# A change to a kernel

A Trainium2 kernel in raw Bass. Each change is traced through the code before it is run; then its result is given, and at the end why.

## The inputs

From the reference program:

~~~python
D_MODEL = 1024
BATCH = 1
SEQ = 512
DEPTH = 2
DEC_BATCH = 8
DEC_SEQ = 1
PAST_LEN = 4096
PAGE_SIZE = 128
N_EVEN = (DEPTH + 1) // 2
N_ODD = DEPTH // 2
POOL_WINDOWS = (2, 4, 8, 16)
POOL_GROUPS = len(POOL_WINDOWS)
POOL_WIDTH = D_MODEL // 2
POOL_GW = POOL_WIDTH // POOL_GROUPS
POOL_BUF = max(POOL_WINDOWS) - 1
MLSTM_HEADS = 4
MLSTM_WIDTH = D_MODEL // 2
MLSTM_HEAD_DIM = MLSTM_WIDTH // MLSTM_HEADS
MLSTM_CHUNK = 128
MIX_WIDTH = POOL_WIDTH + MLSTM_WIDTH
IN_AB = POOL_WIDTH + 4 * MLSTM_WIDTH + 2 * MLSTM_HEADS
S5_GROUP_WIDTH = 16
S5_GROUPS = D_MODEL // S5_GROUP_WIDTH
S5_STATE = 64
S5_CHUNK = 128
S5_DT_MIN = 1e-3
S5_DT_MAX = 1e-1
MOE_GROUPS = 4
MOE_EXPERTS_PER_GROUP = 8
MOE_EXPERTS = MOE_GROUPS * MOE_EXPERTS_PER_GROUP
MOE_TOP_K = 2
MOE_HIDDEN = 256
RMS_EPS = 1e-6
kernel_name = 'hybrid_pool_mlstm_s5_hmoe_step'
~~~

The reference program's inputs, by name, type and shape:

~~~text
x_prompt: float32 [1, 512, 1024]
x_sample: float32 [8, 1, 1024]
state_pool: float32 [1, 8, 15, 512]
state_mlstm_c: float32 [1, 8, 4, 128, 128]
state_mlstm_n: float32 [1, 8, 4, 128]
state_mlstm_m: float32 [1, 8, 4]
state_s5_re: float32 [1, 8, 64, 64]
state_s5_im: float32 [1, 8, 64, 64]
norm_mix: float32 [2, 1024]
norm_ffn: float32 [2, 1024]
norm_final: float32 [1024]
w_in_ab: float32 [1, 1024, 2568]
b_gates: float32 [1, 8]
pool_w: float32 [1, 4, 128, 128]
pool_scale: float32 [1, 512]
w_out_ab: float32 [1, 1024, 1024]
s5_lam_re: float32 [1, 64, 64]
s5_lam_im: float32 [1, 64, 64]
s5_log_step: float32 [1, 64]
s5_b_re: float32 [1, 64, 64, 16]
s5_b_im: float32 [1, 64, 64, 16]
s5_c_re: float32 [1, 64, 16, 64]
s5_c_im: float32 [1, 64, 16, 64]
s5_d: float32 [1, 1024]
w_glu: float32 [1, 1024, 2048]
moe_w_group: float32 [2, 1024, 4]
moe_b_group: float32 [2, 4]
moe_w_expert: float32 [2, 1024, 32]
moe_b_expert: float32 [2, 32]
moe_w_gate: float32 [2, 32, 1024, 256]
moe_w_up: float32 [2, 32, 1024, 256]
moe_w_down: float32 [2, 32, 256, 1024]
~~~

## The kernel

This version passes the check below. Parts that the changes do not touch are left out, as marked.

~~~python
from contextlib import ExitStack
from math import pi
import numpy as np
import concourse.bass as bass
from concourse import mybir
F32 = mybir.dt.float32
I32 = mybir.dt.int32
ALU = mybir.AluOpType
ACT = mybir.ActivationFunctionType
AX = mybir.AxisListType.X
P = 128
D = 1024
# ... lines 13 to 29 left out
E = 32
# ... lines 31 to 42 left out
for _name, _n in [("ident", P), ("before", P), ("ones", P), ("causal", P), ("window", 4 * NS),
# ... lines 44 to 48 left out
def constants():
# ... lines 50 to 54 left out
    put("ident", np.eye(P, dtype=np.float32))
# ... lines 56 to 79 left out
X_AT = 0
CONST_AT = X_AT + 5 * D
GB_AT = CONST_AT + CONSTS + CONSTS % 2
# ... lines 83 to 85 left out
ARENA = 207 * 256
class PsumRing:
    def __init__(self, jobs, full, freed):
        self.jobs, self.full, self.freed = jobs, full, freed
        self.at = {name: n for n, (name, _) in enumerate(jobs)}
        assert len(self.at) == len(jobs)
        seen, self.count = {}, []
        for _, eng in jobs:
            seen[eng] = seen.get(eng, 0) + 1
            self.count.append(seen[eng])
    def slot(self, *name):
        return self.at[name] % 4
    def wait_free(self, pe, *name):
        n = self.at[name]
        if n >= 4:
            self.wait_emptied(pe, *self.jobs[n - 4][0])
    def wait_full(self, eng, *name):
        eng.wait_ge(self.full, self.at[name] + 1)
    def wait_emptied(self, eng, *name):
        n = self.at[name]
        eng.wait_ge(self.freed[self.jobs[n][1]], self.count[n])
# ... lines 107 to 114 left out
def jobs_of_kernel():
# ... lines 116 to 132 left out
    j += [(("k", 0), "act"), (("k", 1), "act"), (("us",), "dve"), (("u", 0), "act"), (("u", 1), "act"), (("zs", 0), "dve")]
    for q in range(1, 4):
        j += [(("u", q + 1), "act"), (("zs", q), "dve")]
    j += [(("u", q), "act") for q in (5, 6, 7)] + [(("zs", q), "dve") for q in (4, 5, 6)]
    j += [(("zs", 7), "dve")] + [(("y", q), "act") for q in range(4)] + [(("yT", 0), "act"), (("yT", 1), "act")]
# ... lines 138 to 142 left out
def bass_hybrid_step(nc, T):
    ctx = ExitStack()
    with ctx:
        sems = {}
        def sem(name):
            if name not in sems:
                sems[name] = ctx.enter_context(nc.semaphore(name))
            return sems[name]
        arena = ctx.enter_context(nc.sbuf_tensor("arena", [P, ARENA], F32))
# ... lines 152 to 156 left out
        ps = ctx.enter_context(nc.psum_tensor("ps", [P, 8, 512], F32))
        def place(at, *shape, parts=P, base=0):
            n = int(np.prod(shape))
            assert at + n <= ARENA
            a = arena[base:base + parts, at:at + n]
# ... lines 162 to 168 left out
        def const(name, parts=P):
            at, n = CONST[name]
            return arena[0:parts, CONST_AT + at:CONST_AT + at + n]
# ... lines 172 to 177 left out
        ident, before, ones, causal = const("ident"), const("before"), const("ones"), const("causal")
# ... lines 179 to 196 left out
        OH, PRE, both = small(5, E), small(5, E), small(E)
# ... lines 198 to 200 left out
        LISTS = arena[:, LIST_AT:small_at[0]]
# ... lines 202 to 206 left out
        vs, us, sos = small(H, NS), small(H, NS), small(H, NS)
# ... lines 208 to 216 left out
        def slot(*name):
            s = ring.slot(*name)
            return ps[:, 2 * s:2 * s + 2, :]
        def slot_flat(*name):
            return slot(*name).rearrange("p b n -> p (b n)")
        ring = PsumRing(jobs_of_kernel(), sem("psum_full"),
                        {"dve": sem("psum_emptied_by_dve"), "act": sem("psum_emptied_by_act")})
# ... lines 224 to 379 left out
        SMALL_ROLE, ROWS_ROLE = 2, 3
        def role(l, n):
            s = ring.slot(*ROLES[l][n])
            return ps[:, 2 * s:2 * s + 2, :]
        def main_slot(l, k):
            return role(l, k % 2)
        def pos_slot(l, k):
            if k < 3:
                return role(l, SMALL_ROLE)[:, 1, E * k:E * k + E]
            return main_slot(l, 1)[:, k - 3, 0:E]
        def list_slot(l, b):
            return role(l, ROWS_ROLE)[:, b, 0:E]
        def total_slot(l):
            return role(l, SMALL_ROLE)[:, 0, P:P + E]
# ... lines 394 to 397 left out
        def _(sp):
            def load(dst, src, name):
                sp.dma_start(dst, src).then_inc(sem(name), 16)
            for i in range(TILES):
                load(X[:, i, :], every_fourth(T["x_prompt"], i), f"tile_in_{i}")
                if i == 0:
                    load(GB, T["norms"][0], "norm_in")
                    load(place(CONST_AT, CONSTS), T["const"], "consts")
# ... lines 406 to 455 left out
            sp.dma_start(T["pool_us"], us).then_inc(sem("stored"), 16)
# ... lines 457 to 480 left out
            def load_gate_up(l, e, i, s):
                sp.dma_start(WGU[l][i][s], T["w_gu"][l][bass.ds(e, 1)].rearrange("e p k n -> p (e k) n")
                             ).then_inc(sem(f"wgu_in_{l}_{i}_{s}"), 16)
            def load_down(l, p, i, b):
                sp.dma_start(WD[l][i][b], T["w_down"][l][b][bass.ds(p, 1)].rearrange("j p k n -> p (j k) n")
                             ).then_inc(sem(f"wd_in_{l}_{i if l else b}"), 16)
# ... lines 487 to 556 left out
            ring.wait_full(sp, "zs", 1)
# ... lines 558 to 560 left out
            ring.wait_full(sp, "zs", 7)
# ... lines 562 to 580 left out
            sp.wait_ge(sem("routed"), routed(1, "main", 4))
            for s in range(2):
                load_gate_up(1, 4 + s, 2, s)
            sp.wait_ge(sem("routed"), routed(1, "lg", 4))
# ... lines 585 to 598 left out
        def _(pe):
            def full(mm):
                mm.then_inc(ring.full, 1)
            def transposes(name, pieces):
                ring.wait_free(pe, *name)
                for out, in_ in pieces:
                    k = in_.shape[0]
                    mm = pe.transpose(out, in_, ident[0:k, 0:k])
# ... lines 607 to 734 left out
            def sample_product(o, x, w_of):
                for k0 in range(0, KC, 4):
                    for b in range(2):
                        for q in range(4):
                            kc = k0 + q
                            mm = pe.matmul(o[32 * q:32 * q + NS, b, :], x[:, kc, SEQ:NT],
                                           w_of(kc)[:, b * 512:(b + 1) * 512], start=k0 == 0, stop=k0 == KC - 4)
                return mm
            def router(l, x, tokens_of, w, w_ready):
                emitted = [0]
                def done(mm, *job):
                    assert ROUTED[emitted[0]] == job
                    emitted[0] += 1
                    mm.then_inc(sem("routed"), 1)
                def first_use(n):
                    ring.wait_emptied(pe, *ROLES[l][n])
                def main(k, *between):
                    if k < 2:
                        first_use(k)
                    else:
                        pe.wait_ge(sem("x_tile"), 10 * l + k - 1)
                    o = main_slot(l, k)
                    i = ORDER[k]
                    if i == TILES:
                        if l == 0:
                            pe.wait_ge(sem("mlstm_parts"), 4)
                        done(sample_product(o, x, lambda kc: w[:, kc]), "main", k)
                        return
                    for q in range(4):
                        b, k0 = (q // 2, 4 * (q % 2)) if k else (q % 2, 4 * (q // 2))
                        if k == 0:
                            w_ready(q)
                        for kc in range(k0, k0 + 4):
                            mm = pe.matmul(o[:, b, :], tokens_of(kc, i), w[:, kc, b * 512:(b + 1) * 512],
                                           start=kc == 0, stop=kc == KC - 1)
                        if q < len(between):
                            for what, kk in between[q]:
                                what(kk)
                    done(mm, "main", k)
                def transpose(k):
                    i = ORDER[k]
                    n = ROWS[i]
                    if k == 0:
                        first_use(ROWS_ROLE)
                    else:
                        pe.wait_ge(sem("tr_copied"), 5 * l + k)
                    pe.wait_ge(sem("x_tile"), 10 * l + k + 1)
                    o = role(l, ROWS_ROLE)
                    for kc in range(KC):
                        mm = pe.transpose(o[:, kc // 4, (kc % 4) * P:(kc % 4) * P + n], X[0:n, i, kc * P:(kc + 1) * P],
                                          ident[0:n, 0:n])
                    done(mm, "tr", k)
                def logits(k):
                    n = ROWS[ORDER[k]]
                    if k == 0:
                        first_use(SMALL_ROLE)
                    else:
                        pe.wait_ge(sem("lg_read"), 5 * l + k)
                    pe.wait_ge(sem("tr_copied"), 5 * l + k + 1)
                    o = role(l, SMALL_ROLE)
                    for kc in range(KC):
                        mm = pe.matmul(o[0:n, 0, 0:36], HTB[l][k % 2][:, kc, 0:n], WR[l][:, kc], start=kc == 0,
                                       stop=kc == KC - 1)
                    done(mm, "lg", k)
                def position(k):
                    t = ORDER[k]
                    n = ROWS[t]
                    pe.wait_ge(sem("chosen"), 5 * l + k + 1)
                    if k in (1, 2):
                        pe.wait_ge(sem("ranked"), 5 * l + 1)
                    o = pos_slot(l, k)[0:n]
                    mm = pe.matmul(o, before[0:n, 0:n], OH[0:n, t], start=True, stop=k == 0)
                    if k:
                        mm = pe.matmul(o, ones[:, 0:n], PRE[:, k] if k > 1 else OH[:, ORDER[0]], start=False, stop=True)
                    if k != 1:
                        done(mm, "pos", k)
                def list_part(b, k):
                    t = ORDER[k]
                    n = ROWS[t]
                    for j in range(2):
# ... lines 815 to 841 stand in the diff
                mm = list_part(0, 4)
                mm.then_inc(sem(f"list_done_{l}"), 1)
                pe.wait_ge(sem("lg_read"), 5 * l + 5)
                done(pe.matmul(total_slot(l), ones, both, start=True, stop=True), "total", 0)
                for b in range(2):
                    pe.wait_ge(sem("first_copied"), 2 * l + b + 1)
                    transpose_tokens(l, 0, b)
                pe.wait_ge(sem("weighted"), l + 1)
                for k in range(5):
                    mm = list_part(1, k)
                mm.then_inc(sem(f"list_done_{l}"), 1)
            def transpose_tokens(l, half, b):
                for q in range(4):
                    kc = 4 * b + q
                    mm = pe.transpose(ps[:, b, q * P:(q + 1) * P], XG[l][half][:, kc * P:(kc + 1) * P], ident)
                mm.then_inc(sem(f"xt_done_{l}"), 1)
            def experts(l):
                def turns(r):
                    if not isinstance(r, int):
                        pe.wait_ge(sem(f"lists_{l}"), 3 * r + 1)
                        for b, what in enumerate((ids, ohw)):
                            for q in range(10):
                                mm = pe.matmul(ps[:, b, 0:E], OHR_AGAIN[l][q], what[:, q % 5, q // 5], start=q == 0,
                                               stop=q == 9)
                            mm.then_inc(sem(f"list_done_{l}"), 1)
                    if isinstance(r, int):
                        pe.wait_ge(sem("most_ready"), l + 1)
                    else:
                        pe.wait_ge(sem(f"lists_{l}"), 3 * r + 3)
                    pe.sem_inc(sem("marks"), 1)
                    def tokens(p, half, b):
                        pe.wait_ge(sem(f"xg_in_{l}_{half}"), 8 * (p - half) + 128 * r + 16 * half)
                        transpose_tokens(l, half, b)
                    def hidden(p, s):
                        pe.wait_ge(sem(f"act_ready_{l}"), 2 * p + E * r + s + 3)
                        pe.transpose(ps[:, 4 + s, 0:P], ACTB[l][s], ident).then_inc(sem(f"at_done_{l}"), 1)
                    def loads(i):
                        return -(-(EP - i) // SLOTS[l])
                    def down(p, i, lap):
                        pe.wait_ge(sem(f"at_ready_{l}"), 2 * p + E * r + 2)
                        pe.wait_ge(sem(f"y_ready_{l}"), 2 * p + E * r + 2)
                        for b in range(2):
                            if l == 0:
                                pe.wait_ge(sem(f"wd_in_{l}_{b}"), 16 * lap + 256 * r + 16)
                            elif b == 0:
                                pe.wait_ge(sem(f"wd_in_{l}_{i}"), 32 * lap + 32 * loads(i) * r + 32)
                            for f in range(2):
                                for s in range(2):
                                    mm = pe.matmul(ps[CAP * s:CAP * s + CAP, 6 + b, :], AT[l][s][:, CAP * f:CAP * f + CAP],
                                                   WD[l][i][b][:, 2 * s + f], start=f == 0, stop=f == 1)
                            mm.then_inc(sem(f"down_done_{l}"), 1)
                    def pair(p, half, i, lap, follows=True):
                        for s in range(2):
                            pe.wait_ge(sem(f"wgu_in_{l}_{i}_{s}"), 16 * lap + 16 * loads(i) * r + 16)
                            pe.wait_ge(sem(f"xt_ready_{l}"), 2 * p + E * r + 2)
                            for kc in range(KC):
                                for f in range(2):
                                    mm = pe.matmul(ps[CAP * f:CAP * f + CAP, 2 + s, 0:256],
                                                   XT[l][:, kc, CAP * s:CAP * s + CAP],
                                                   WGU[l][i][s][:, kc, 256 * f:256 * f + 256],
                                                   start=kc == 0, stop=kc == KC - 1)
                            mm.then_inc(sem(f"gu_done_{l}"), 1)
                        if isinstance(r, int) and not follows:
                            pe.wait_ge(sem("picks_made"), l + 1)
                            for t in range(5):
                                mm = pe.transpose(pick_slot(t), PICK[l][:, t], ident)
                            mm.then_inc(sem("picks_by_pe"), 1)
                        for s in range(2):
                            hidden(p, s)
                            if follows:
                                tokens(p + 1, 1 - half, s)
                        down(p, i, lap)
                        if l == 0 and isinstance(r, int):
                            pe.wait_ge(sem("v_ready"), p + 1)
                            pe.wait_ge(sem("m_copied"), p + 1)
                            for j in range(2):
                                for ri in range(2):
                                    mm = pe.transpose(ps[:, 4 + j, P * (1 + ri):P * (2 + ri)],
                                                      (VR, VI)[ri][half][:, j].rearrange("p l c -> p (l c)"),
                                                      ident)
# ... lines 922 to 926 left out
                        with pe.Fori(0, EP // 2 - 1) as k:
                            for half in range(2):
                                pair(2 * k + half, half, 0, 2 * k + half)
                        if isinstance(r, int):
                            pe.wait_ge(sem("most_ready"), l + 1)
                            most_rows = pe.value_load(most[0:1, l:l + 1], min_val=0, max_val=NT)
                        pair(EP - 2, 0, 0, EP - 2)
                        pair(EP - 1, 1, 0, EP - 1, follows=False)
                    else:
                        with pe.Fori(0, 2) as k:
                            for q in range(6):
                                pair(6 * k + q, q % 2, q % 3, 2 * k + q // 3)
                        if isinstance(r, int):
                            pe.wait_ge(sem("most_ready"), l + 1)
                            most_rows = pe.value_load(most[0:1, l:l + 1], min_val=0, max_val=NT)
                        for p in range(12, EP):
                            pair(p, p % 2, p % 3, p // 3, follows=p < EP - 1)
                    if isinstance(r, int):
                        order = combined_order(l)
                        def stored(k):
                            t = order[k]
                            pe.wait_ge(sem(f"tile_in_{t}"), 32 * l + 48)
                            m = ROWS[t]
                            for b in range(2):
                                pe.matmul(last_slot(k)[0:m, b, :], ident[0:m, 0:m],
                                          YG[l][t][1][0:m, 512 * b:512 * b + 512], start=True, stop=False)
                        def picked(k):
                            t = order[k]
                            m = ROWS[t]
                            for b in range(2):
                                mm = pe.matmul(last_slot(k)[0:m, b, :], PICK[l][:, t, 0:m], YL[l][:, b], start=False, stop=True)
                            mm.then_inc(sem("picks_by_pe"), 1)
                        pe.wait_ge(sem("picks_by_act"), 2 * l + 1)
                        stored(0)
                        pe.wait_ge(sem(f"y_ready_{l}"), E + 2)
                        pe.wait_ge(sem("picks_by_act"), 2 * l + 2)
                        picked(0)
                        for k in range(1, 5):
                            if k == 3 and l == 0:
                                pe.wait_ge(sem("m_copied"), 17)
                            if k == 4:
                                pe.wait_ge(sem(f"combined_{l}"), 1)
                            stored(k)
                            picked(k)
                        return most_rows
                    pe.wait_ge(sem(f"y_ready_{l}"), E * r + E + 2)
                def drained():
                    pe.wait_ge(sem(f"combined_{l}"), 5)
                    if l == 0:
                        pe.wait_ge(sem("m_copied"), 17)
                    pe.wait_ge(sem(f"y_ready_{l}"), E + 2)
                n = turns(0)
                with pe.If(n > CAP):
                    drained()
                    with pe.Fori(1, ROUNDS) as r:
                        with pe.If(n > r * CAP):
                            turns(r)
                    if l == 0:
                        pe.wait_ge(sem("pad_ready"), 2)
                drained()
            def mixed_ready(q):
                if q == 0:
                    for g in range(4):
                        ring.wait_emptied(pe, "pw", g)
                elif q == 1:
                    heads(3)
                elif q == 2:
                    ring.wait_emptied(pe, "hT", TILES - 1)
            router(0, MIX, lambda kc, i: MIX[:, kc, i * P:(i + 1) * P], WOUT, mixed_ready)
            experts(0)
            pe.wait_ge(sem("bd_ready"), 2)
            def tap_products(n):
                ring.wait_free(pe, "k", n)
                o = slot("k", n)[:, 0, :]
                for pb in range(4):
                    for pq in range(4):
                        pr = 16 * n + 4 * pb + pq
                        out = o[32 * pq:32 * pq + 32, pb * P:(pb + 1) * P]
                        pe.matmul(out, BD[0][:, pr], GR[:, pr, 0:L], start=True, stop=False)
                        mm = pe.matmul(out, BD[1][:, pr], GI[:, pr, 0:L], start=False, stop=True)
                full(mm)
            for n in range(2):
                tap_products(n)
            pe.wait_ge(sem("pad_ready"), 1)
            o = slot("us")
            rows_of_pad = PAD.rearrange("p g c -> p (g c)")
            transposes(("us",), [(o[:, n // 8, (n % 8) * XSROWS:(n % 8 + 1) * XSROWS], rows_of_pad[:, n * P:(n + 1) * P])
                                 for n in range(GU // 4)])
            pe.wait_ge(sem("h_2"), 5)
            rows_of_tiles = HX.rearrange("p g i c -> p (g i c)")
            def in_chunks(q):
# ... lines 1018 to 1028 stand in the diff
                        for g2 in range(2):
                            mm = pe.matmul(o[64 * g2:64 * g2 + 64, ri, j * SC:(j + 1) * SC],
                                           M[:, pr, ri, 64 * g2:64 * g2 + 64], U[:, 2 * pr + g2, 0:SC],
                                           start=True, stop=True)
                full(mm)
            def outs_of(pr):
                return [slot("y", pr // 4)[0:SC, b, pr % 4 * P:(pr % 4 + 1) * P] for b in range(2)]
            def from_inputs(pr, start=True):
                for b, out in enumerate(outs_of(pr)):
                    pe.matmul(out, U[:, 2 * pr + b, NS:UC], taps_of_group(pr, b), start=start, stop=False,
                              skip_group_check=True)
            def from_states(pr):
                for h_, g_ in ((HR, GR), (HI, GI)):
                    for b, out in enumerate(outs_of(pr)):
                        half = slice(64 * b, 64 * b + 64)
                        mm = pe.matmul(out, h_[half, pr], g_[half, pr, 1:L + 1], start=False, stop=h_ is HI,
                                       skip_group_check=True)
                return mm
            def wait_states(q):
                if q in (0, 4, 6):
                    pe.wait_ge(sem("states_in"), (1, 3, 4)[q // 3])
                if q == 0:
                    pe.wait_ge(sem("ends_ready"), 1)
            def turned(kc):
                ring.wait_emptied(pe, "y", kc)
                o = slot("yT", kc)
                at = (kc % 4) * P
                transposes(("yT", kc), [(o[:, l // 4, (l % 4) * SC:(l % 4 + 1) * SC],
                                         YK[kc // 4][0:SC, l, at:at + P]) for l in range(L)])
            in_chunks(0)
            in_chunks(1)
            driven(0)
            for q in range(1, 4):
                in_chunks(q + 1)
                driven(q)
            for q in (5, 6, 7):
                in_chunks(q)
            for q in (4, 5, 6):
                driven(q)
            driven(7)
            pe.wait_ge(sem("taps_in_0"), 16 * L)
            ring.wait_emptied(pe, "us")
            for q in range(4):
                ring.wait_free(pe, "y", q)
                for j in range(4):
                    from_inputs(4 * q + j, start=j == 0)
            for q in range(4):
                wait_states(q)
                for j in range(4):
                    mm = from_states(4 * q + j)
                full(mm)
            turned(0)
            turned(1)
            pe.wait_ge(sem("taps_in_1"), 16 * L)
            for q in range(4, 8):
                ring.wait_free(pe, "y", q)
                wait_states(q)
                for j in range(4):
                    from_inputs(4 * q + j)
                    mm = from_states(4 * q + j)
                full(mm)
                turned(q - 2)
            turned(6)
            def w_of(kc):
                return WGL_HALVES[kc // 4][:, kc % 4]
            def glu(i, kcs=range(KC)):
                o = slot("gl", 0, i)
                n = ROWS[i]
                if kcs[0] == 0:
                    ring.wait_free(pe, "gl", 0, i)
                if i == TILES:
                    full(sample_product(o, YT, w_of))
                    return
                for kc in kcs:
                    if i == 0:
                        ring.wait_emptied(pe, "yT", kc)
                    if i == 0 and kc % 4 == 0:
                        pe.wait_ge(sem(f"w_in_{kc // 4}"), 16 * 5 + 16)
                    for b in range(2):
                        mm = pe.matmul(o[0:n, b, :], YT[:, kc, i * P:i * P + n],
# ... lines 1109 to 1160 left out
        def _(act):
# ... lines 1162 to 1197 left out
            for n in range(4):
# ... lines 1199 to 1205 left out
                give(act, a.copy(us[:, n], src[:, 1, 2 * P:2 * P + NS]), "z", n)
# ... lines 1207 to 1259 left out
            def router(l, gate):
                n = 2 * l + 1
                def squares(k):
                    act.wait_ge(sem("x_tile"), 10 * l + k + 1)
# ... lines 1264 to 1266 left out
                def turned(k):
                    act.wait_ge(sem("routed"), routed(l, "tr", k))
                    m = ROWS[ORDER[k]]
                    a.copy(HTB[l][k % 2][:, :, 0:m],
                           role(l, ROWS_ROLE).rearrange("p b (k n) -> p (b k) n", n=P)[:, :, 0:m]
# ... lines 1272 to 1300 left out
                if l:
                    step(a.activation(warm, ident[:, 0:1], ACT.Sigmoid))
                gate(4)
                if l:
                    step(a.activation(warm, ident[:, 0:1], ACT.Sqrt))
# ... lines 1306 to 1311 left out
                for b in range(2):
                    act.wait_ge(sem("first_rows"), 2 * l + b + 1)
                    a.copy(XG[l][0][:, 512 * b:512 * b + 512], main_slot(l, 0)[:, b, :]).then_inc(sem("first_copied"), 1)
            def experts(l):
                def turns(r):
                    if isinstance(r, int):
                        step(a.activation(warm, ident[:, 0:1], ACT.Silu))
# ... lines 1319 to 1343 left out
                step(a.activation(warm, ident[:, 0:1], ACT.Sqrt))
# ... lines 1345 to 1408 left out
            ring.wait_full(act, "zs", 7)
# ... lines 1410 to 1432 left out
            def gate(ch, k):
# ... lines 1434 to 1440 left out
                elif ch:
                    act.wait_ge(sem("routed"), routed(1, "main", k))
                    src = main_slot(1, k)[:, 1, :]
# ... lines 1444 to 1452 left out
        def _(dve):
# ... lines 1454 to 1457 left out
                ins.then_inc(sem("dve_steps"), 1)
                dve.wait_ge(sem("dve_steps"), chain[0])
# ... lines 1460 to 1465 left out
            for l in range(2):
                for name in ("act_ready", "y_ready"):
                    dve.sem_inc(sem(f"{name}_{l}"), 2)
# ... lines 1469 to 1526 left out
            for g_ in range(4):
                w = 2.0 ** -(g_ + 1)
                tt(sos[:, g_], slot_flat("ws")[:, g_ * NS:(g_ + 1) * NS], us[:, g_], ALU.add)
                ins = v.scalar_tensor_tensor(DT[:, g_, SEQ:NT], sos[:, g_], w, us[:, g_], ALU.mult, ALU.subtract)
# ... lines 1531 to 1647 left out
            def choose(l, k):
# ... lines 1649 to 1651 left out
                dve.wait_ge(sem("routed"), routed(l, "lg", k))
                v.scalar_tensor_tensor(LG[0:n, t], role(l, SMALL_ROLE)[0:n, 0, 0:36], rstd[0:n, one], BR[l][0:n],
# ... lines 1654 to 1675 left out
            def rank(l, k):
                t = ORDER[k]
                n = ROWS[t]
                dve.wait_ge(sem("routed"), routed(l, "pos", max(k, 2) if k else 0))
# ... lines 1680 to 1682 left out
                v.tensor_scalar(OHR[l][5 + t][0:n], const("iota")[0:n], RK[0:n, 1, t:t + 1], None, ALU.is_equal
                                ).then_inc(sem("ranked"), 1)
                dve.wait_ge(sem("ranked"), 5 * l + k + 1)
# ... lines 1686 to 1692 left out
            def mixed(k):
                i = ORDER[k]
                dve.wait_ge(sem("routed"), routed(0, "main", k))
                n = ROWS[i]
                if i == TILES:
                    ins = sum_parts(X[0:n, i, :].rearrange("p (b n) -> p b n", b=2), False, main_slot(0, k))
                else:
                    ins = v.tensor_tensor(X[0:n, i, :], X[0:n, i, :],
                                          main_slot(0, k).rearrange("p b n -> p (b n)"), ALU.add)
                ins.then_inc(sem("x_tile"), 1)
                dve.wait_ge(sem("x_tile"), k + 1)
# ... lines 1704 to 1717 left out
            def router(l, produce):
# ... lines 1719 to 1751 left out
                dve.wait_ge(sem("first_held"), 5 * l + 4)
                first_slots(step, v, l, 4).then_inc(sem("first_held"), 1)
# ... lines 1754 to 1766 left out
                dve.wait_ge(sem("routed"), routed(l, "total", 0))
# ... lines 1768 to 1792 left out
            def experts(l):
                def lists_again(r):
# ... lines 1795 to 1815 left out
                    held, _ = rows_of_lists(l, ps[:, 0, 0:E], nstep)
# ... lines 1817 to 1823 left out
                def turns(r):
                    if not isinstance(r, int):
                        lists_again(r)
                    def pair(p, k, half, follows, last=False):
# ... lines 1828 to 1843 left out
                        else:
                            if not (isinstance(k, int) and isinstance(r, int) and k + r == 0):
# ... lines 1846 to 1848 left out
                                dve.wait_ge(sem(f"y_out_{l}_{half}"), gone)
# ... lines 1850 to 1943 left out
                dve.sem_inc(sem("x_tile"), 5)
            router(0, mixed)
            experts(0)
            take(dve, "us")
            dve.wait_ge(sem("u_cleared"), 1)
            src = slot("us")[:, :, 0:8 * XSROWS].rearrange("p b (n k) -> p b n k", k=XSROWS)
# ... lines 1950 to 1957 left out
            give(dve, ins, "us")
            dve.wait_ge(sem("turns_in_0"), 16)
            def rotated(q):
                half, at = q // 4, 4 * (q % 4)
                take(dve, "zs", q)
                z = slot("zs", q)[:, :, 0:4 * SC].rearrange("p r (j n) -> p r j n", j=4)
# ... lines 1964 to 1969 left out
                give(dve, v.tensor_copy(SZ[:, :, 4 * q:4 * q + 4], z[:, :, :, 0:NS]), "zs", q)
# ... lines 1971 to 1979 left out
            def states(half, first, count):
                prs = slice(PAIRS // 2 * half + first, PAIRS // 2 * half + first + count)
                x, y, tc, ts_ = (a_[:, first:first + count] for a_ in (RRI[half][:, 0], RRI[half][:, 1],
# ... lines 1983 to 2009 left out
            def gated(ch, k):
# ... lines 2011 to 2013 left out
                if ch:
                    dve.wait_ge(sem("routed"), routed(1, "main", k))
                    o = main_slot(1, k)
# ... lines 2017 to 2038 left out
                if ch:
                    ins.then_inc(sem("x_tile"), 1)
                    dve.wait_ge(sem("x_tile"), 10 + k + 1)
# ... lines 2042 to 2048 left out
        def _(pool):
# ... lines 2050 to 2089 left out
            for _ in range(3):
# ... lines 2091 to 2134 left out
            def experts(l):
                pool.wait_ge(sem("x_tile"), 10 * l + 5)
                for k in range(4):
                    pool.wait_ge(sem("ranked"), 5 * l + k + 1)
                    first_slots(step, g_, l, k).then_inc(sem("first_held"), 1)
                    pool.wait_ge(sem("first_held"), 5 * l + k + 1)
# ... lines 2141 to 2164 left out
                def turns(r):
                    pool.wait_ge(sem(f"lists_{l}"), 3 * r + 2)
                    pool.sem_inc(sem("marks"), 1)
                    def gather(p, half):
# ... lines 2169 to 2175 left out
                        g_.indirect_dma_start(out=XG[l][half], out_offset=None, in_=hd,
                                              in_offset=bass.IndirectOffsetOnAxis(ap=now, axis=0),
                                              bounds_check=NT - 1, oob_is_err=False
                                              ).then_inc(sem(f"xg_in_{l}_{half}"), 16)
                    def scatter(p, half):
# ... lines 2181 to 2186 left out
                        g_.indirect_dma_start(out=yd[l], out_offset=bass.IndirectOffsetOnAxis(ap=now, axis=0),
                                              in_=YE[l][half], in_offset=None,
                                              bounds_check=2 * NT - 1, oob_is_err=False
                                              ).then_inc(sem(f"y_out_{l}_{half}"), 16)
# ... lines 2191 to 2219 left out
                    if not isinstance(r, int):
                        scatter(EP - 1, 1)
                        for s in range(2):
                            pool.wait_ge(sem(f"y_out_{l}_{s}"), 128 * r + 128 - 16 * s)
# ... lines 2224 to 2291 left out
            ring.wait_emptied(pool, "zs", 7)
# ... lines 2293 to 2301 left out
def kernel(**inputs):
# ... lines 2303 to 2357 left out
    us = o["pool_us"].transpose(2, 1, 0).reshape(NS, 1, 512)
    cn = o["cn_p"].transpose(1, 2, 0)
    return (o["y"][None, :SEQ], o["y"][SEQ:, None],
            o["pool_p"].transpose(2, 1, 0).reshape(1, 1, 15, 512), cn[None, None, :, :P], cn[None, None, :, P],
            o["m_p"][:, 0][None, None], ungroup(o["s5_p"][:, 0])[None, None], ungroup(o["s5_p"][:, 1])[None, None],
            np.concatenate([o["pool_s"], us], axis=1)[None],
            o["c_s"].transpose(1, 0, 2).reshape(1, NS, H, P, P), o["n_s"].reshape(1, NS, H, P), o["m_s"][None],
            ungroup(o["s5_sr"]).transpose(2, 0, 1)[None], ungroup(o["s5_si"]).transpose(2, 0, 1)[None])
~~~

## The check

Each version is built for the chip and then run in the instruction-level simulator with its race detector on. The run must end, and the outputs must be finite and agree with the reference within bounds. A version can fail by a data race, a semaphore race, a deadlock, NaN or inf, wrong values, a read of memory that it has not written, or a refusal by the build. The simulator fills memory that was never written with NaN and refuses most reads of bytes that still belong to an earlier tile.

## Change 1, to the kernel above

~~~diff
--- before.py
+++ after.py
@@ -815,27 +815,34 @@
                         mm = pe.matmul(list_slot(l, b), OHR[l][5 * j + t][0:n], (ids, ohw)[b][0:n, t, j],
                                        start=k + j == 0, stop=k == 4 and j == 1)
                     return mm
+                def busy(count):
+                    for _ in range(count):
+                        pe.matmul(role(l, SMALL_ROLE)[:, 1, P:4 * P], ident, arena[:, CONST_AT:CONST_AT + 3 * P],
+                                  start=True, stop=True)
                 main(0)
                 main(1, [(transpose, 0)], [(logits, 0)])
                 main(2, [(transpose, 1)], [(logits, 1)], [(position, 0)])
                 main(3)
                 main(4, [(transpose, 2)], [(logits, 2), (transpose, 3)], [(logits, 3), (position, 1), (position, 2)])
+                busy(5)
                 transpose(4)
                 position(3)
+                busy(4)
                 logits(4)
-                for k in range(4):
-                    pe.wait_ge(sem("ranked"), 5 * l + k + 1)
-                    list_part(0, k)
-                position(4)
                 def first_rows(k, b):
                     t = ORDER[k]
                     n = ROWS[t]
                     return pe.matmul(main_slot(l, 0)[:, b, :], HELD[l][0:n, k], X[0:n, t, 512 * b:512 * b + 512],
                                      start=k == 0, stop=k == 4)
-                pe.wait_ge(sem("first_held"), 5 * l + 4)
                 for k in range(4):
+                    pe.wait_ge(sem("ranked"), 5 * l + k + 1)
+                    list_part(0, k)
+                for k in range(4):
+                    pe.wait_ge(sem("first_held"), 5 * l + k + 1)
                     for b in range(2):
                         first_rows(k, b)
+                    if k == 1:
+                        position(4)
                 pe.wait_ge(sem("first_held"), 5 * l + 5)
                 for b in range(2):
                     first_rows(4, b).then_inc(sem("first_rows"), 1)
@@ -1018,11 +1025,13 @@
                 transposes(("u", q), [(slot("u", q)[:, 0, j * P:(j + 1) * P],
                                        rows_of_tiles[:, (4 * q + j) * P:(4 * q + j + 1) * P]) for j in range(4)])
             def driven(q):
+                ring.wait_free(pe, "zs", q)
+                o = slot("zs", q)
                 if q == 0:
+                    for _ in range(8):
+                        pe.matmul(o[:, 0, 0:3 * P], ident, arena[:, CONST_AT:CONST_AT + 3 * P], start=True, stop=True)
                     pe.wait_ge(sem("us_ahead"), 1)
-                ring.wait_free(pe, "zs", q)
                 ring.wait_emptied(pe, "u", q)
-                o = slot("zs", q)
                 for j in range(4):
                     pr = 4 * q + j
                     for ri in range(2):
~~~

### Trace

1. The hunks, in order.
 - Hunk 1a defines `busy(count)`. It issues matmuls into `role(l, SMALL_ROLE)[:, 1, P:4 * P]`, which is the second bank of that slot, columns 128 to 511, all 128 partitions. The operands are `ident` and 384 columns from `CONST_AT`.
 - Hunk 1b calls `busy(5)` after `main(4, ...)` and `busy(4)` between `position(3)` and `logits(4)`.
 - Hunk 1c defines `first_rows` earlier and keeps the `ranked` / `list_part` loop. It replaces the single wait `first_held >= 5*l + 4` by a wait per `k`, and moves `position(4)` behind `first_rows(1, 1)`.
 - Hunk 2, in `driven(q)`, moves `wait_free` and `o` up. For `q == 0` it adds eight matmuls into `o[:, 0, 0:3 * P]` ahead of the wait on `us_ahead`.

2. Operands of `busy`. `ident`, `before` and `ones` are the first three constants, P columns each as the name list prints them, so 384 columns from `CONST_AT` are loaded by `load(place(CONST_AT, CONSTS), T["const"], "consts")`. The same stretch already feeds PE in `transpose` (`ident`) and `position` (`before`, `ones`). The output is 384 fp32 in one bank. Legal, and nothing unwritten is read.

3. Does `start=True` in `busy` damage other results in that bank? The bank holds `pos_slot(l, k)` for k < 3: `role(l, SMALL_ROLE)[:, 1, E * k:E * k + E]`, columns 0 to 95. The Trainium skill's PSUM page says that a first matmul clears written bits over the whole 2 KiB bank, not data. The groups of `position(0)`, `(1)` and `(2)` all end with `stop` before `busy(5)`, since TensorE runs matmuls in program order. No later matmul adds to columns 0 to 95. The values stay.

4. Who reads that bank while `busy` writes it? DVE's `rank(l, k)` begins with `dve.wait_ge(sem("routed"), routed(l, "pos", max(k, 2) if k else 0))`. For k = 1 and k = 2 it therefore starts only after `position(2)` has finished. The lines 1680 to 1682 that consume the position are left out, but the wait on "pos" and the write of `RK` that feeds `OHR` leave `pos_slot` as the thing waited for; GpSimd cannot read PSUM.

5. Does PE wait for those reads before `busy(5)`? `position(1)` and `position(2)` run in the third `between` of `main(4)`, after q = 2. What follows on PE is the q = 3 part: four `kc` trips writing `main_slot(l, 0)` with no wait, because `w_ready(q)` is called only for k = 0. Then `done(mm, "main", 4)`, and at once `busy(5)`. `busy` has no wait.
 The last waits before it are those of `position(2)`: `chosen >= 5*l + 3` and `ranked >= 5*l + 1`. With l = 0 these are 3 and 1. `ranked >= 1` covers only `rank(0, 0)`. The reads of `rank(0, 1)` and `rank(0, 2)` cannot have begun, since they need the increment from `position(2)` itself. So each can still be pending when `busy(5)` begins, after four more matmuls. No semaphore chain leads from either read to `busy(5)`.

6. Do disjoint columns save it? DVE reads columns 32 to 95, PE writes 128 to 511, same bank and same partitions. The Trainium skill's PSUM page states that TensorE writing and VectorE reading one bank and quadrant at once is a collision even at disjoint columns, and gives the rule to guard by bank.
 The code itself follows this. `if k in (1, 2): pe.wait_ge(sem("ranked"), 5 * l + 1)` holds `position(1)`, which writes columns 32 to 63, until DVE is done with columns 0 to 31. Likewise `pe.wait_ge(sem("lg_read"), 5 * l + 5)` stands ahead of `total_slot`, columns 128 to 159, although the logits occupy 0 to 35. The four q = 3 matmuls give no order. The suspicion is followed to a finding: an unordered bank conflict, for l = 0 and again for l = 1.

7. `busy(4)`. Ahead of it come `transpose(4)` (waits on `tr_copied >= 5*l + 4` and `x_tile >= 10*l + 5`) and `position(3)` (wait on `chosen >= 5*l + 4`). Whether DVE's `rank(1)` and `rank(2)` come before the fourth `chosen` is decided in lines 1719 to 1751, left out. The printed waits include none on `ranked >= 5*l + 3`, so this call stays open. It does not alter step 6.

8. The moved `position(4)`. It writes `main_slot(l, 1)[:, 1, 0:E]`. `position(3)` uses bank 0 of that slot, so `rank(l, 3)` reads another bank. `first_rows` writes `main_slot(l, 0)`, a different slot, so the open groups there keep their bits. The emission order tested by `assert ROUTED[emitted[0]] == job` is unchanged: "lg" 4, "pos" 4, "total".
 Can it deadlock? Before `position(4)`, PE now waits on `first_held` 1 and 2 (l = 0). Pool gives those after `x_tile >= 5` and `ranked >= 1, 2`. `rank(1)` needs only "pos" 2. None of them needs "pos" 4, so the order closes.

9. The per-k waits on `first_held`. Pool increments one at a time and waits for its own increment, so value k + 1 means `HELD` column k is written. Does the earlier start overtake the reader of `main(4)` in `main_slot(l, 0)`? Pool's `experts` opens with `pool.wait_ge(sem("x_tile"), 10 * l + 5)`, so even `first_held` = 1 follows DVE's fifth tile. That closes. The list groups in `list_slot(l, 0)` sit in the `ROWS_ROLE` slot, whose last copy `logits(4)` awaited through `tr_copied >= 5*l + 5`.

10. `driven(0)`. The jobs run k0, k1, us, u0, u1, zs0, so four places before ("zs", 0) stands ("k", 1), and `wait_free` awaits act's emptying of it before the dummy matmuls. DVE and ACT touch ("zs", 0) only after `full`, which comes after the real products. Those use `start=True`, so dummy values in their columns are overwritten. The waits on `us_ahead` and on "u" 0 still precede the reads of `U`. Swapping two waits on PE adds no cycle that the printed lines show.

11. Weighing. `driven`, the `first_held` split and the move of `position(4)` all hold. `busy(5)` writes the bank from which DVE takes positions 1 and 2, and no semaphore separates them. The missing order is certain on every schedule; an actual overlap in time depends on DVE's progress, which leaves a detector that looks only at real overlap some room to pass. The forecast is a race over PSUM, met first in the router of layer 0, with values otherwise intact.

Verdict before the run: it fails with a data race (chance of passing: 27 in 100).

### Result

The version failed with a data race.

~~~text
PsumBankConflict: PSUM bank conflict (core 0): DVE READ(ps) and the earlier PE WRITE(ps) both use PSUM bank 3, partitions 0-31, and nothing orders them: the earlier instruction is PE instruction #696 and engine DVE is only synchronized with PE instructions through #679.
Prior Instruction I-1555 :  PE Matmult out=[dt.float32@ps_set+1664:[[4096, 128], [1, 384]]] in=[dt.float32@arena_set+5120:[[52992, 128], [1, 384]], dt.float32@arena_set+5120:[[52992, 128], [1, 128]]] start_tensor_calc=True stop_tensor_calc=True tile_size=(128, 128) tile_position=(0, 0) 
Current Instruction I-6406 : DVE TensorTensor wait:S[routed]>=14 out=[dt.float32@arena_set+9508:[[52992, 128], [1, 64]]] in=[dt.float32@arena_set+9188:[[52992, 128], [1, 64]], dt.float32@ps_set+1568:[[4096, 128], [0, 2], [1, 32]]] op=AluOpType.mult  update:S[dve_steps]++1
~~~

## Trying a fix

PE's write at 1664 is column 128 of bank 3, the output of `busy`; DVE's read at 1568 is column 32, position 1, under `routed` 14. The target bank must have no pending reader, in both `busy` calls.

~~~diff
--- before.py
+++ after.py
@@ -818,5 +818,5 @@
                 def busy(count):
                     for _ in range(count):
-                        pe.matmul(role(l, SMALL_ROLE)[:, 1, P:4 * P], ident, arena[:, CONST_AT:CONST_AT + 3 * P],
+                        pe.matmul(main_slot(l, 1)[:, 1, P:4 * P], ident, arena[:, CONST_AT:CONST_AT + 3 * P],
                                   start=True, stop=True)
                 main(0)
~~~

Before `busy(5)`, `transpose(3)` has awaited `x_tile` 10*l + 4, which follows the reads of `main(3)`. Until `position(4)`, no result lands in bank 1 of `main_slot(l, 1)`; `position(3)` uses bank 0, and `position(4)` starts afresh. No wait is added, so no new deadlock arises. The remaining risk is a reader of `main(3)` in a left-out line that `x_tile` does not cover, or a second fault in the moved waits; both look small. Chance of passing: 88 in 100.

The patched version passed the check.

The run confirms that `main_slot(l, 1)[:, 1, P:4 * P]` is a safe target for both `busy` calls in the simulator; the patched version was not run on a chip. The patch cures the fault: the fillers no longer write the bank that DVE reads, no wait is added, and every filler matmul stays. The `first_held` split, the moved `position(4)` and the `driven(0)` fillers passed together, none tested alone.

## Why change 1 failed

The deciding rule is in the Trainium skill's PSUM page and the message alike: two engines on one bank and quadrant must be ordered, even at disjoint columns. Before the change, within a layer's router only positions 0 to 2 were written in that bank. `position(1)` waited on `ranked`, and nothing in the router wrote there after `position(2)`. By that page an overlap on a chip raises `PSUM_COLLISION` and can spoil the read; whether these two overlap there was not tried.

The trace in hindsight. Steps 4 to 6 found the bank and DVE's reads of it.

Step 7 rested on left-out lines and left `busy(4)` open. The message's numbers settle it: #679 is the last matmul of `main(4)`, and then come the five of `busy(5)`, the eight of `transpose(4)` and the two of `position(3)`, so #696 is the second matmul of `busy(4)`; the patched version moves both calls at once. The checker objects to missing order, so the room that step 11 left to a detector of real overlaps did not apply. The patched version keeps the split `first_held` waits and the moved `position(4)`, which supports steps 8 and 9 in the simulator.

To carry over. When filler matmuls are added to keep PE busy, find every access by another engine to the PSUM bank and the 32-partition quadrants they write, not only to their columns, and check that semaphores order each one before the first filler or after the last.
